# A change to a kernel

A Trainium2 kernel in Tile. Each change is traced through the code before it is run; then its result is given, and at the end why.

## The inputs

From the reference program:

~~~python
D_MODEL = 1024
BATCH = 1
SEQ = 256
DEPTH = 2
CHUNK = 64
N_MIXERS = 2
D_FF = 256 * ((8 * D_MODEL // 3 + 255) // 256)
RMS_EPS = 1e-6
L2_EPS = 1e-6
SC_WIDTH = 3
GDN_HEAD_DIM = 128
GDN_K_HEADS = D_MODEL // 128
GDN_V_HEADS = 2 * GDN_K_HEADS
GDN_KEY_DIM = GDN_K_HEADS * GDN_HEAD_DIM
GDN_VAL_DIM = GDN_V_HEADS * GDN_HEAD_DIM
GDN_CONV_WIDTH = 4
GDN_CONV_DIM = 2 * GDN_KEY_DIM + GDN_VAL_DIM
GDN_IN_DIM = GDN_CONV_DIM + GDN_VAL_DIM + 2 * GDN_V_HEADS
N_SC_LAYERS = (DEPTH + 1) // 2
N_GDN_LAYERS = DEPTH // 2
N_NORMS = 6
DEPTH_2 = 1
NSA_HEADS = 8
NSA_KV_HEADS = 2
NSA_HEAD_DIM = 64
NSA_GROUP = NSA_HEADS // NSA_KV_HEADS
NSA_WIDTH = NSA_HEADS * NSA_HEAD_DIM
CMP_BLOCK = 32
CMP_STRIDE = 16
SLC_BLOCK = 64
SLC_TOPK = 16
WINDOW = 512
Q_BLOCK = 128
FORCE_SCORE = 1e4
NEG_INF = -1e30
RWKV_HEADS = 8
RWKV_HEAD_DIM = 64
RWKV_WIDTH = RWKV_HEADS * RWKV_HEAD_DIM
DECAY_RANK = 64
ICLR_RANK = 64
VRES_RANK = 32
GATE_RANK = 128
LNX_EPS = 1e-5 * RWKV_HEAD_DIM
EPS = 1e-6
def setup_inputs(seed=0):
    out = dict(first_inputs(seed))
    for name, value in second_inputs(seed + 1).items():
        if name != "x":
            out[name + "_2"] = value
    return out
def setup_inputs(seed=0):
    import zlib
    import numpy as np
    out = dict(_drawn_inputs(seed))
    spreads = {}
    factors = {'gdn_dt_bias': 53.976,
     'gdn_norm_w': 4.634,
     'qk_gain_2': 8.0,
     'cmp_pe_2': 7.28,
     'rwkv_w_up_2': 4.495,
     'rwkv_k_k_2': 34.162,
     'rwkv_k_a_2': 3.441,
     'rwkv_ln_w_2': 3.864,
     'rwkv_ln_b_2': 23.71,
     'gdn_a_log': 8.0}
    for name, (base, spread) in spreads.items():
        noise = np.random.default_rng([zlib.crc32(name.encode()), seed]).standard_normal(out[name].shape)
        drawn = base * np.exp(spread * noise) if base else spread * noise
        out[name] = __import__('jax').numpy.asarray(drawn.astype(out[name].dtype))
    for name, factor in factors.items():
        out[name] = (out[name] * factor).astype(out[name].dtype)
    return out
~~~

## The kernel

This version passes the check below. Parts that the changes do not touch are left out, as marked.

~~~python
import heapq
import numpy as np
import concourse.bass as bass
import concourse.bacc as bacc
import concourse.tile as tile
from concourse import mybir
from concourse.bass_utils import run_bass_kernel_spmd
F32 = mybir.dt.float32
F32R = mybir.dt.float32r
U32 = mybir.dt.uint32
AF = mybir.ActivationFunctionType
ALU = mybir.AluOpType
AX = mybir.AxisListType
PSUM = bass.MemoryType.PSUM
P = 128
D = 1024
T = 256
KD = D // P
# ... lines 19 to 30 left out
class Product:
    def __init__(self, name, index, kt, cols, groups=(), rows=None):
        rows = rows or [[(k * P, P)] for k in range(kt)]
        self.kt = kt
        self.cols = [c if isinstance(c, tuple) else (name, index, c, rows) for c in cols]
        self.groups = list(groups) + [1] * (len(cols) - sum(groups))
        self.order = []
        c = 0
        for n in self.groups:
            self.order += [(k, c + i) for k in range(kt) for i in range(n)]
# ... lines 41 to 86 left out
def stream_tiles():
    for s in SEQUENCE:
        p = PRODUCTS[_key(s)]
        for k, c in p.order:
            yield p, k, c
N_TILES = sum(1 for _ in stream_tiles())
N_CHUNKS = -(-N_TILES // CT)
def stream_array(inputs):
    out = np.zeros((N_CHUNKS, P, CT * P), np.float32)
    for i, (p, k, c) in enumerate(stream_tiles()):
        name, index, cols, rows = p.cols[c]
# ... lines 98 to 100 left out
        for r0, h in rows[k]:
            at = s * P
            for c0, width in cols:
# ... lines 104 to 142 left out
for _n, _w, _ in param_parts():
# ... lines 144 to 146 left out
def param_array(inputs):
    return np.concatenate([np.ascontiguousarray(f(inputs), dtype=np.float32) for _, _, f in param_parts()], axis=1)
# ... lines 149 to 174 left out
def const_array():
    return np.concatenate([a for _, a in CONST_PARTS], axis=1).astype(np.float32)
class Staged:
    def __init__(self, *stages):
        self.stages = stages
        self.items = []
    def __call__(self, i, r):
        self.items.append([0, i, r, {}])
        self.advance()
    def advance(self):
        for it in reversed(self.items):
            it[0] += 1
            self.stages[it[0] - 1](it[1], it[2], it[3])
        self.items = [it for it in self.items if it[0] < len(self.stages)]
    def flush(self):
        while self.items:
            self.advance()
class Pace:
    GRAIN = 64
    LATE = {"tensor": 0.0, "vector": 0.13, "scalar": 0.16}
    def __init__(self):
        self.at = dict.fromkeys(("tensor", "vector", "scalar", "gpsimd", "sync"), 0.0)
        self.queue = 0.0
        self.written, self.read = {}, {}
# ... lines 199 to 204 stand in the diff
        name = getattr(t, "tag", None) or t.name
        key = name, ap.offset, ap.ap
        if key not in self.known:
            pitch = t.shape[1:]
            pitch = int(np.prod(pitch)) if len(pitch) else 1
            p0, c0 = divmod(ap.offset, pitch)
            cols = np.array([c0])
            for stride, n in ap.ap[1:]:
                if stride:
                    cols = (cols[:, None] + stride * np.arange(n)).ravel()
            cols = np.unique(cols // self.GRAIN).tolist()
            rows = range(p0 // 32, (p0 + ap.ap[0][1] - 1) // 32 + 1)
            if bass.MemoryType.DRAM in str(getattr(t, "_space", bass.MemoryType.DRAM)) or name.startswith("bank"):
                cols, rows = [0], [0]
            self.known[key] = [(name, r, c) for r in rows for c in cols]
        return self.known[key]
    def when(self, *aps):
        return max([max(self.written.get(g, (0.0, ""))[0], self.read.get(g, (0.0, ""))[0]) for ap in aps for g in self.parts(ap)]) + 0.2
    def price(self, engine, op, out, ins, kw):
        n = 1
        for d in (ins[0] if op == "tensor_reduce" else out).shape[1:]:
            n *= d
        if engine == "tensor":
            return self.columns(op, out, ins)[0] / 2400 + 0.0025
        held = 0.06 if hasattr(kw.get("scale"), "tensor") or hasattr(kw.get("bias"), "tensor") else 0.0
        bank = ins and self.parts(ins[0])[0][0].startswith("bank")
        if engine == "scalar":
            return (0.05 if bank else 0.09) + n * 0.00084 + 1.5 * held + (0.09 if "accum_out" in kw else 0.0)
        if engine == "gpsimd":
# ... lines 234 to 239 left out
    def columns(self, op, out, ins):
        n, m = (int(np.prod(a.shape[1:])) for a in (out, ins[0]))
        if op == "transpose":
            return 2 * n, 2 * n
        if ins[0].dtype == F32R:
# ... lines 245 to 247 left out
        return 4 * max(n, 96 if m > 64 else 64), n * ins[0].shape[0] / (32 if m > 64 else 64)
    def ranks(self):
        n = len(self.nodes)
        before = [[(j, max(late, 0.0)) for j, late in x[2].items()] for x in self.nodes]
        after = [[] for _ in range(n)]
        for i, x in enumerate(before):
            for j, late in x:
                after[j].append((i, late))
        left = [0.0] * n
        for i in range(n - 1, -1, -1):
            left[i] += self.nodes[i][1]
            for j, late in before[i]:
                left[j] = max(left[j], left[i] + late)
        best = None
        order = [-t for t in left]
        for _ in range(ROUNDS):
            start, end = self.schedule(order, before, after, True)
            if best is None or max(end) < best[0]:
                best = max(end), start
            order = [-t for t in self.schedule([-t for t in end], after, before, False)[1]]
        rank = [0] * n
# ... lines 269 to 295 stand in the diff
            start[i], end[i] = t, t + price
            free[e] = end[i]
            for j, late in after[i]:
                can[j] = max(can[j], end[i] + late)
# ... lines 300 to 305 stand in the diff
        for i in sorted(range(len(rank)), key=lambda i: rank[i]):
            e, ins = self.nodes[i][0], self.issued[i].ins
            if e in last:
                tc.add_manual_dep(ins, last[e], mybir.DependencyInfo(mybir.DependencyClass.NoSync, mybir.DependencyReason.DATA),
                                  reason="order")
            last[e] = ins.name
    def node(self, engine, op, out, ins, outs, price):
        i = len(self.nodes)
        before = {}
        def follow(j):
            if j is not None:
# ... lines 317 to 322 stand in the diff
                readers = self.readers.setdefault(g, [])
                if readers and g[0].startswith("bank"):
                    before.setdefault(readers[-1], 0.0 if self.nodes[readers[-1]][0] == engine else 0.2)
                if readers[-1:] != [i]:
                    readers.append(i)
        for ap in outs:
            for g in self.parts(ap):
                follow(self.writer.get(g))
                for j in self.readers.pop(g, ()):
                    if j != i:
                        follow(j)
                self.writer[g] = i
        if engine == "tensor" and out.dtype == F32 and ins and ins[0].dtype == F32R:
            if self.stream is not None and self.stream not in before:
                before[self.stream] = -(1 - ALPHA) * price
            self.stream = i
# ... lines 339 to 344 stand in the diff
            self.at[engine] += 1.3
            before = dict.fromkeys(self.table_users or ([self.load] if self.load is not None else []), 0.0)
            self.load, self.table_users = len(self.nodes), []
            self.nodes.append((engine, 1.3, before, None))
            return
        self.uses_table = op == "activation" and args[2] in (AF.Exp, AF.Ln, AF.Silu, AF.Sigmoid, AF.Tanh)
        aps = [a for a in args if hasattr(a, "tensor")]
        out, ins = aps[0], aps[1:] + [a for n, a in kw.items() if hasattr(a, "tensor") and n != "accum_out"]
        outs = [out] + [a for n, a in kw.items() if n == "accum_out"]
        start = self.at[engine]
        def follow(table, ap):
            t = start
            for g in self.parts(ap):
                at, by = table.get(g, (0.0, engine))
                t = max(t, at + (self.LATE.get(engine, 0.2) if by == engine else 0.2))
            return t
        for ap in ins:
            start = max(start, follow(self.written, ap))
        for ap in outs:
            start = max(start, follow(self.written, ap), follow(self.read, ap) if engine != "tensor" else start)
            if engine == "tensor":
                start = max([start] + [self.read.get(g, (0.0, ""))[0] + 0.2 for g in self.parts(ap)])
        if op == "dma_start":
            price = max(0.45, 4.0 * np.prod([n for _, n in out.ap]) / 360e3)
        else:
            price = self.price(engine, op, out, ins, kw)
        self.node(engine, op, out, ins, outs, price)
        if op == "dma_start":
            self.at[engine] = start + 0.06
            n = 4
            for _, c in out.ap:
                n *= c
            self.queue = max(self.queue, start) + n / 360e3
            end = self.queue + 2.0
            engine = "dma"
        else:
            end = self.at[engine] = start + price
        for ap in ins:
            for g in self.parts(ap):
                if self.read.get(g, (0.0,))[0] < end:
                    self.read[g] = end, engine
        for ap in outs:
            for g in self.parts(ap):
                self.written[g] = end, engine
class Timed:
    def __init__(self, engine, name, pace):
        self.engine, self.name, self.pace = engine, name, pace
    def __getattr__(self, op):
        f = getattr(self.engine, op)
        def issue(*args, **kw):
            self.pace.issue(self.name, op, args, kw)
            i = f(*args, **kw)
            self.pace.issued.append(i)
            return i
        return issue
class Engines:
    def __init__(self, nc):
        self.pace = Pace()
        for n in self.pace.at:
            setattr(self, n, Timed(getattr(nc, n), n, self.pace))
class Chain:
    def __init__(self, steps, banks=(), temps=()):
        self.steps, self.banks, self.temps = steps, banks, temps
# ... lines 408 to 412 left out
    def temp(self):
        self.temp_at += 1
        return self.temps[(self.temp_at - 1) % len(self.temps)]
def alternate(*steps):
    steps = [[s, None] for s in steps]
    while steps:
        for s in list(steps):
            if s[1] is not None:
                yield s[1]
            try:
                s[1] = next(s[0])
            except StopIteration:
                steps.remove(s)
class Streamer:
    def __init__(self, K, n_raw=6, n_split=7):
# ... lines 428 to 436 left out
        self.split = 0
        self.pos = 0
    def load_to(self, n):
        while self.loaded < min(n, N_CHUNKS):
# ... lines 441 to 443 left out
    def split_to(self, n):
        while self.split < min(n, self.n_split):
            i = self.split
# ... lines 447 to 450 left out
            self.nc.scalar.activation(h, r, AF.Copy)
            self.nc.vector.tensor_sub(l, r, h)
            self.split += 1
            if s + ST == CT:
                self.load_to(c + 1 + len(self.raw))
    def split_ahead(self, n):
        at = self.nc.pace.at
        while self.split < min(n, self.n_split) and max(at["vector"], at["scalar"]) < at["tensor"] + IDLE:
            self.split_to(self.split + 1)
    def ready(self):
        i = self.pos // ST
        return self.K.when(self.lo[i % len(self.lo)]) if i < self.split else None
    def next(self):
        c, s = divmod(self.pos, ST)
        self.split_to(c + 1 + min(s, NEAR))
        if s:
            self.split_ahead(c + 1 + self.ahead)
        self.pos += 1
        i = c % len(self.hi)
        return self.hi[i][:, s * P:(s + 1) * P], self.lo[i][:, s * P:(s + 1) * P]
REGIONS = {"a0": 4096, "a1": 4096, "a2": 3072, "fg": 2048}
class Kernel:
    def __init__(self, nc, pool, psum, wstream, params, consts, xt, lowrank, w1, out):
# ... lines 474 to 492 left out
        self.half = pool.tile([P, 4, KD], F32, name="half")
# ... lines 494 to 508 left out
        for i, (a, b) in enumerate(((1, 2), (2, 4), (4, 8))):
# ... lines 510 to 514 left out
        for i, (l, j) in enumerate(((0, 1), (0, 5), (1, 1), (1, 5))):
            nc.vector.tensor_scalar(self.half[:, i], self.gain(l, j), 0.5, None, op0=ALU.mult)
    def region(self, tag, dtype=F32):
        n = self.regions[tag] = self.regions.get(tag, 0) + 1
        return self.pool.tile([P, REGIONS[tag]], dtype, name=f"{tag}_{n}", tag=tag)
    def hidden(self, **kept):
        a = [kept.get(t) or self.region(t, F32R) for t in ("a0", "a1", "a2")]
        slot = lambda n: a[n // 16][:, n % 16 * T:(n % 16 + 1) * T]
# ... lines 523 to 590 left out
    def take(self, *aps):
        b = self.side_bank()
        yield self.when(b, *aps)
        return b
    def dense(self, *args, **kw):
        for _ in self.dense_steps(*args, **kw):
# ... lines 597 to 602 left out
        at = self.nc.pace.at
        live = self.live = list(chains)
# ... lines 605 to 624 left out
    def dense_steps(self, key, x, evac, step, prepare=None, hooks=(), each=None, at_group=None, late=None, banks=7, lead=LEAD, gate=None):
# ... lines 626 to 630 left out
        for g, n in enumerate(p.groups):
            rs = []
            for i in range(n):
                half = (c + i) % step % 2 if n == 1 else 0
# ... lines 635 to 638 left out
            for k in range(p.kt):
# ... lines 640 to 648 left out
                if k < 2 and n == 6:
                    xs = [x(c, k)]
# ... lines 651 to 719 left out
        slot = lambda n: self.arG[:, n * T:(n + 1) * T]
# ... lines 721 to 749 left out
    def gdn(self, prepare, post_gain, then):
        nc = self.nc
        a0, a1, a2 = (self.region(t) for t in ("a0", "a1", "a2"))
        G = self.arG
        kq = a0.rearrange("p (w h t) -> p w h t", w=2, t=T)
        kT, qT = kq[:, 0], kq[:, 1]
        TT = a1.rearrange("p (c h t) -> p c h t", c=2, t=P)
        S1 = a2[:, 0:2048].rearrange("p (h t) -> p h t", t=P)
        vtok = G[:, 0:4096].rearrange("p (c h t) -> p c h t", c=2, t=P)
# ... lines 759 to 762 left out
        M = self.arM
        ktok = M[:, 0:1024].rearrange("p (h t) -> p h t", t=P)
# ... lines 765 to 776 left out
        vs, parts, kept = [], {}, {}
# ... lines 778 to 853 left out
            nc.tensor.matmul(b[:, :16], self.const("before"), g[:, 0], start=True, stop=True)
# ... lines 855 to 870 left out
                    nc.tensor.matmul(b, self.const("before"), gm, start=True, stop=True)
# ... lines 872 to 908 left out
        def scores():
            yield until("decays", 1)
            for q in range(4):
                yield until("norms", q + 1)
                v4 = lambda a: a.rearrange("p (k r) t -> p k r t", r=2)
                for hh in range(2):
# ... lines 915 to 920 left out
                    hs = slice(2 * h, 2 * h + 2)
                    for r in range(2):
                        nc.vector.tensor_mul(qke[:, 2 * h + r], TT[:, :, 2 * h + r], b[:, :, P:])
                    for c in range(2):
                        for r in range(2):
                            n = 2 * h + r
                            nc.vector.scalar_tensor_tensor(TT[:, c, n], TT[:, c, n], beta[:, c, n:n + 1], b[:, c, :P],
                                                           op0=ALU.mult, op1=ALU.mult)
                nc.vector.tensor_mul(v4(qg[:, 4 * q:4 * q + 4]), v4(qg[:, 4 * q:4 * q + 4]),
                                     qT[:, 2 * q:2 * q + 2, None, P:].to_broadcast([P, 2, 2, P]))
        def chain():
# ... lines 932 to 934 left out
            vds, sqs, os = {}, {}, {}
            def values(q):
                hs = slice(4 * q, 4 * q + 4)
                b = yield from heads4(vtok[:, 0, hs], TT[:, 0, hs])
                for h in range(4):
                    nc.tensor.matmul(b[:, h], TT[:, 0, 4 * q + h], vtok[:, 0, 4 * q + h], start=True, stop=True)
                vds[q] = self.side_temp().rearrange("p (h t) -> p h t", h=4)
                nc.vector.tensor_mul(vds[q], b, bc(btail[:, hs], P))
                nc.vector.tensor_mul(vtok[:, 0, hs], b, bc(beta[:, 0, hs], P))
            def state(q):
                hs = slice(4 * q, 4 * q + 4)
                b = yield from heads4(vds[q])
                for k in range(2):
                    nc.tensor.matmul(b[:, 2 * k:2 * k + 2], ktok[:, 2 * q + k], vds[q][:, 2 * k:2 * k + 2], start=True, stop=True)
                nc.scalar.activation(S1[:, hs], b, AF.Copy)
            def carried(q):
                hs = slice(4 * q, 4 * q + 4)
                b = yield from heads4(S1[:, hs])
# ... lines 953 to 956 left out
                nc.vector.tensor_mul(t, b, bc(eG[:, hs], P))
                nc.vector.tensor_sub(vtok[:, 1, hs], vtok[:, 1, hs], t)
            def values1(q):
                hs = slice(4 * q, 4 * q + 4)
                b = yield from heads4(vtok[:, 1, hs], TT[:, 1, hs])
                for h in range(4):
                    nc.tensor.matmul(b[:, h], TT[:, 1, 4 * q + h], vtok[:, 1, 4 * q + h], start=True, stop=True)
                nc.vector.tensor_mul(vtok[:, 1, hs], b, bc(beta[:, 1, hs], P))
            for n in range(7):
                for i, f in enumerate((values, state, carried, values1)):
# ... lines 967 to 971 left out
            for n in range(9):
                if n < 8:
                    k = 2 * n
                    b = os[n] = yield from self.take(vtok[:, 1, k:k + 2])
                    for h in range(2):
                        for c in range(2):
                            r = b[:, h * T + c * P:h * T + (c + 1) * P]
                            nc.tensor.matmul(r, vtok[:, c, k + h], qke[:, k + h, c], start=True, stop=c == 0)
# ... lines 980 to 983 left out
                if n:
# ... lines 985 to 990 left out
                    nc.vector.tensor_mul(ob, os[n - 1], r)
                    nc.vector.scalar_tensor_tensor(ob, ob, self.pcol("gdn_norm", 0), zb, op0=ALU.mult, op1=ALU.mult)
                    nc.scalar.activation(flat(oh[:, k:k + 2]), ob, AF.Copy)
                    nc.vector.tensor_sub(flat(ol[:, k:k + 2]), ob, flat(oh[:, k:k + 2]))
                    for h in range(2):
                        parts[k + h] = oh[:, k + h], ol[:, k + h]
# ... lines 997 to 999 left out
        def side():
            yield from scores()
            tall = TT.rearrange("p c h t -> p (c h) t")
            blk, low, dt = a2[:, 0:1024], a2[:, 1024:2048], a2[:, 2048:3072]
            self.to_blocks(tall, dt, blk)
            for q in range(2):
# ... lines 1006 to 1008 left out
                nc.scalar.activation(ktok[:, 4 * q:4 * q + 4], b.rearrange("p (h t) -> p h t", h=4), AF.Copy)
# ... lines 1010 to 1014 left out
            yield from alternate(*(self.inverse(TT[:, c], dtv[:, 16 * c:16 * c + 16], dv[:, 16 * c:16 * c + 16],
# ... lines 1016 to 1018 left out
            for c in range(2):
                for q in range(4):
                    x = vtok[:, c, 4 * q:4 * q + 4]
# ... lines 1022 to 1029 left out
        def out_ready(g, k):
            if g == 0:
                yield lambda: k in parts
                yield self.when(*parts[k])
        def main():
            yield from self.dense_steps("gdn_in", x, evac, 1, prepare, [lambda: self.stat_now(self.rb)],
                                        banks=lambda g: 7 if g < 3 else 3)
            yield from self.dense_steps("gdn_out", lambda c, k: parts[k], lambda m, r: self.post(m, r[0], post_gain, then), 1,
# ... lines 1038 to 1043 left out
    def to_blocks(self, TT, compact, blk):
        M = TT.shape[1]
        d = compact.rearrange("p (m i) -> p m i", i=32)
        for q in range(4):
            s = slice(32 * q, 32 * q + 32)
            self.nc.scalar.activation(d[s], TT[s, :, s], AF.Copy)
        d = d.rearrange("p m i -> p i m")
        if M == 16:
# ... lines 1052 to 1056 left out
    def invert_blocks(self, blk, low, negated=False):
        nc = self.nc
        A = blk.rearrange("p (j i) -> p j i", i=32)
# ... lines 1060 to 1071 left out
    def inverse(self, TT, dt, d, temps, negated=False):
        nc = self.nc
        M = 16
        temps = iter([temps[i % len(temps)] for i in range(5)])
        sign = 1.0 if negated else -1.0
        x = next(temps).rearrange("p (m t) -> p m t", t=32)
        dn = [next(temps).rearrange("p (m t) -> p m t", t=64) for _ in range(2)]
        px = yield from self.take(TT)
        px = px.rearrange("p (m t) -> p m t", t=32)
        for m in range(M):
            for u in range(2):
                a, b = slice(64 * u, 64 * u + 32), slice(64 * u + 32, 64 * u + 64)
                nc.tensor.matmul(px[b, m], TT[a, m, b], d[a, m], start=True, stop=True)
        for u in range(2):
            b = slice(64 * u + 32, 64 * u + 64)
            nc.scalar.activation(x[b], px[b], AF.Copy)
        for q in range(4):
            s = slice(32 * q, 32 * q + 32)
            nc.scalar.activation(TT[s, :, s], dt[s], AF.Copy)
        for i, t in enumerate(dn):
            ms = slice(8 * i, 8 * i + 8)
            nc.vector.memset(t[0:32, :, 32:64], 0.0)
            nc.vector.tensor_copy(t[0:32, :, 0:32], d[0:32, ms])
            nc.scalar.activation(t[32:64, :, 32:64], d[32:64, ms], AF.Copy)
        py = yield from self.take()
        pd = yield from self.take(x)
        py, pd = (b.rearrange("p (m t) -> p m t", t=32) for b in (py, pd))
        for m in range(M):
            nc.tensor.matmul(pd[32:64, m], dt[32:64, m], x[32:64, m], start=True, stop=True)
        for i, t in enumerate(dn):
            nc.vector.tensor_scalar(t[32:64, :, 0:32], pd[32:64, 8 * i:8 * i + 8], sign, None, op0=ALU.mult)
        for m in range(M):
            for u in range(2):
                a, b = slice(64 * u, 64 * u + 32), slice(64 * u + 32, 64 * u + 64)
                nc.tensor.matmul(py[a, m], x[b, m], dt[b, m], start=True, stop=True)
# ... lines 1107 to 1126 stand in the diff
        G, M, F = self.arG, self.arM, flat4(self.fg)
        ident, heads = self.const("ident"), self.const("heads")
        x = (self.xh, self.xl)
        t256 = lambda a: a.rearrange("p (k t) -> p k t", t=T)
        r_, k_, v_ = t256(G[:, 0:1024]), t256(G[:, 1024:2048]), t256(G[:, 2048:3072])
        wdad = G[:, 3072:3328]
        gd = M[:, 512:768]
        sg = G[:, 3328:4352].rearrange("p (c n) -> p c n", c=2)
        a_ = t256(G[:, 4352:5376])
        SC = G[:, 0:8192].rearrange("p (m w t) -> p m w t", m=16, w=4)
        merge = t256(G[:, 8192:12288])
        KR = A[:, 0:2048].rearrange("p (q c w t) -> p q c w t", q=4, c=2, w=2)
        kt, bt = t256(A[:, 2048:3072]), t256(A[:, 3072:4096])
        lr = A[:, 2048:3072]
        gup = M[:, 0:512]
        tw = M[:, 768:1024]
        vtok = B[:, 0:1024].rearrange("p (c n) -> p c n", c=2)
        ktok, btok = B[:, 1024:1536], B[:, 1536:2048]
# ... lines 1145 to 1147 left out
        U = B[:, 3072:4096].rearrange("p (c n) -> p c n", c=2)
        S = C[:, 0:512].rearrange("p (q n) -> p q n", q=4)
        q_ = t256(C[:, 512:1536])
# ... lines 1151 to 1153 left out
        omu, omk, fs, gl = M[:, 1024:1038], M[:, 1038:1042], M[:, 1042:1050], M[:, 1050:1098]
        kap = M[:, 1098:1099]
        qg = M[:, 1100:1104]
# ... lines 1157 to 1161 left out
        split = {}
        def begin():
# ... lines 1164 to 1166 left out
            nc.vector.tensor_scalar(omu, par("rw_mu"), -1.0, 1.0, op0=ALU.mult, op1=ALU.add)
            nc.vector.tensor_scalar(omk, par("rw_ka"), -1.0, 1.0, op0=ALU.mult, op1=ALU.add)
            nc.vector.tensor_scalar(qg, par("qk_gain"), 0.125, None, op0=ALU.mult)
# ... lines 1170 to 1176 left out
        def s1(i, r, d):
            nc.vector.scalar_tensor_tensor(rw_dst[i], d["s"][:, :T], pc("rw_mu", i), d["y"], op0=ALU.mult, op1=ALU.add)
            done["rw"] = i + 1
        shift = Staged(s0, s1)
        def nsa_evac(i, r):
            if i == 2:
                nc.vector.tensor_mul(gT, r[0][0:24], self.rb[0:24])
            else:
                dst = ([kvc[:, 0], kvc[:, 1], None, ksw[:, 0], ksw[:, 1], vsw[:, 0], vsw[:, 1]] + [q_[:, j] for j in range(4)])[i]
# ... lines 1186 to 1213 left out
        def keys():
# ... lines 1215 to 1217 left out
            m, ad = ALU.mult, ALU.add
            for n in range(7):
                if n < 4:
# ... lines 1221 to 1231 left out
                    nc.scalar.activation(fs[:, 2 * p:2 * p + 1], bv[:, 0, 0, P - 1:P], AF.Copy)
                    nc.scalar.activation(fs[:, 2 * p + 1:2 * p + 2], bv[:, 1, 1, 0:1], AF.Copy)
# ... lines 1234 to 1241 left out
                if 1 < n < 6:
# ... lines 1243 to 1252 left out
                    V.tensor_mul(KR[:, p, :, 1], v2(r_[:, p]), v2(er))
# ... lines 1254 to 1257 left out
                    V.tensor_mul(KR[:, p, :, 0], v2(kn), v2(ea))
# ... lines 1259 to 1273 left out
        def tokens():
            for src, c, dst in ((kt, 0, ktok), (bt, 0, btok), (v_, 0, vtok[:, 0]), (v_, 1, vtok[:, 1])):
# ... lines 1276 to 1278 left out
                nc.scalar.activation(dst, b, AF.Copy)
        def rscores():
            a0 = CCOLS["after"][0]
            mask = self.con.bitcast(U32)[:, a0:a0 + 2 * P][:, None, :].to_broadcast([P, 2, 2 * P])
            for m in range(16):
                nc.gpsimd.memset(SC[:, m], 0.0)
            for c in range(2):
                for h in range(8):
                    p, rs = h // 2, slice(64 * (h % 2), 64 * (h % 2) + 64)
                    b = yield from self.take(bt, kt, KR)
                    rhs = KR[rs, p, c]
                    nc.tensor.matmul(b[:, 0:T], bt[rs, p, c * P:(c + 1) * P], rhs, start=True, stop=True)
                    nc.tensor.matmul(b[:, T:], kt[rs, p, c * P:(c + 1) * P], rhs, start=True, stop=True)
                    nc.vector.copy_predicated(SC[:, 8 * c + h].rearrange("p (a w) t -> p a (w t)", a=2), mask,
                                              b.rearrange("p (a t) -> p a t", a=2))
        def inv():
            blk, low = A[:, 2048:3072], A[:, 3072:4096]
            self.to_blocks(SC[:, :, 0], dt[:, 0:512], blk)
# ... lines 1297 to 1300 left out
            yield from self.inverse(SC[:, :, 0], *(a[:, 0:512].rearrange("p (m t) -> p m t", t=32) for a in (dt, blk)), self.stm[:3], True)
        def rchain():
            nc.vector.memset(S, 0.0)
            f = fs.rearrange("p (q w) -> p q w", w=2)
            hs = [slice(64 * h, 64 * h + 64) for h in range(8)]
            os = [slice(64 * (h % 2), 64 * (h % 2) + 64) for h in range(8)]
            X = self.stm[0:2]
            def given(c):
                b = yield from self.take(SC, vtok)
                for h in range(8):
                    nc.tensor.matmul(b[:, hs[h]], SC[:, 8 * c + h, 2], vtok[:, c, hs[h]], start=True, stop=True)
                nc.scalar.activation(X[c], b, AF.Copy)
            def solve(c):
                b = yield from self.take(X[c])
                for h in range(8):
                    nc.tensor.matmul(b[:, hs[h]], SC[:, 8 * c + h, 0], X[c][:, hs[h]], start=True, stop=True)
                nc.scalar.activation(U[:, c], b, AF.Copy)
# ... lines 1318 to 1339 stand in the diff
            yield from out(0)
            b = yield from self.take(S)
            for h in range(8):
                nc.tensor.matmul(b[:, hs[h]], KR[:, h // 2, 1, 0], S[:, h // 2, os[h]], start=True, stop=True)
            nc.vector.tensor_add(X[1], X[1], b)
            yield from solve(1)
            yield from out(1)
            done["chain"] = 1
        def gnorm():
            r = self.region("a0", F32R)
            h, l = split["rwkv"] = t256(r[:, 0:1024]), t256(r[:, 1024:2048])
            split["nsa"] = t256(r[:, 2048:3072]), t256(r[:, 3072:4096])
            lw = lambda n: par(n)[:, :, None].to_broadcast([P, 4, P])
            for c in range(2):
                cs = slice(c * P, (c + 1) * P)
                y = Y[:, :, cs]
# ... lines 1356 to 1376 left out
                nc.scalar.activation(h[:, :, cs], y, AF.Copy)
# ... lines 1378 to 1390 left out
        gT = M[0:24, 1616:1872]
        cs = M[:, 1616:1856].rearrange("p (c h n) -> p c h n", c=2, h=8)
        sm = self.pad[0][:, 3:]
        hrep = F[:, 1024:1280].rearrange("p (g j n) -> p g j n", g=2, n=32)
        kcn = M[:, 2000:2015]
        hid = sm[0:64, 136:196].rearrange("p (w n) -> p w n", w=2)
        vtk = [self.pad[1 + c][:, 3:].rearrange("p (w d) -> p w d", w=2) for c in range(2)]
        vcm = [self.pad[3 + g][:, 3:].rearrange("p (j d) -> p j d", j=4) for g in range(2)]
        pcm = [a.rearrange("p (h n) -> p h n", n=32) for a in (self.rb2, self.acc)]
        pct = F[:, 1536:2048].rearrange("p (g t) -> p g t", g=2)
        sb = [F[:, 0:768], C[:, 2048:2816]]
        tb = [F[:, 768:1536], M[:, 1104:1872]]
        nsa_temps = [M[:, 1104:1616], F[:, 0:512], F[:, 512:1024]]
        order = [0, 4, 1, 5, 2, 6, 3, 7]
# ... lines 1405 to 1412 left out
        def compress():
            for w in range(2):
# ... lines 1415 to 1417 left out
                for odd in range(2):
                    for g in range(2):
                        r, o = slice(64 * g, 64 * g + 64), slice(64 * odd, 64 * odd + 64)
                        at = src[r, odd:odd + 1]
                        win = bass.AP(tensor=at.tensor, offset=at.offset, ap=[list(at.ap[0]), [2, 16], [16, 15]])
# ... lines 1423 to 1436 left out
            for g in range(2):
                gs = slice(64 * g, 64 * g + 64)
# ... lines 1439 to 1442 left out
            nc.vector.tensor_scalar(kcm, b[:, 0:15], pc("qk_gain", 1), None, op0=ALU.mult)
            nc.vector.memset(hrep, 0.0)
            for g in range(2):
                nc.vector.memset(vcm[g], 0.0)
# ... lines 1447 to 1450 left out
            for g in range(2):
                for j in range(4):
                    js = slice(32 * j, 32 * j + 32)
                    nc.scalar.activation(vcm[g][js, j], b[js, 64 * g:64 * g + 64], AF.Copy)
# ... lines 1455 to 1458 left out
        def norms():
            for need, xx, gs in ((5, ksw, 2), (9, q_[:, 0:2], 0), (11, q_[:, 2:4], 0)):
# ... lines 1461 to 1467 left out
                if gs:
                    for w in range(2):
                        nc.vector.scalar_tensor_tensor(xx[:, w], xx[:, w], pc("qk_gain", gs + w), t[:, w * T:(w + 1) * T],
                                                       op0=ALU.mult, op1=ALU.mult)
                else:
                    nc.vector.scalar_tensor_tensor(flat4(xx), flat4(xx), qg[:, 0:1], t, op0=ALU.mult, op1=ALU.mult)
                if gs:
# ... lines 1475 to 1479 left out
                    for c in range(2):
                        nc.scalar.activation(vtk[c].rearrange("p w d -> p (w d)"), b[:, c * T:(c + 1) * T], AF.Copy)
# ... lines 1482 to 1484 left out
        def compressed():
            for g in range(2):
                gs = slice(64 * g, 64 * g + 64)
                b = yield from self.take(q_, kcn)
                for j in range(4):
                    for c in range(2):
                        nc.tensor.matmul(b[:, (2 * j + c) * 15:(2 * j + c + 1) * 15], q_[gs, j, c * P:(c + 1) * P], kcn[gs],
# ... lines 1492 to 1513 left out
            nc.scalar.activation(pct.rearrange("p g t -> p (g t)"), b, AF.Copy)
        def attention():
# ... lines 1516 to 1519 left out
            parts = lambda s: [s[:, 0:256].rearrange("p (w t) -> p w t", w=2), s[:, 256:768].rearrange("p (w t) -> p w t", w=2)]
            def scores(n):
                h = order[n]
                g, j = h // 4, h % 4
                gs = slice(64 * g, 64 * g + 64)
                b1 = yield from self.take(q_, ksw)
                nc.tensor.matmul(b1, q_[gs, j, P:], ksw[gs].rearrange("p w t -> p (w t)"), start=True, stop=True)
                b0 = yield from self.take()
                nc.tensor.matmul(b0[:, 0:256], q_[gs, j, 0:P], ksw[gs, :, 0:P], start=True, stop=True)
                s0, s1 = parts(sb[n % 2])
# ... lines 1530 to 1537 left out
            def weights(n):
                h = order[n]
                yield self.when(sb[n % 2])
                nc.vector.reciprocal(su[:, h], su[:, h])
                nc.vector.tensor_mul(su[:, h], su[:, h], g3[:, :, h, 1:3])
                v = parts(sb[n % 2])
                for c in range(2):
                    for w in range(2):
                        nc.vector.tensor_scalar(v[c][:, w], v[c][:, w], su[:, h, c, w:w + 1], None, op0=ALU.mult)
            def turned(n):
                s, t = sb[n % 2], tb[n % 2]
                b0 = yield from self.take(s)
                for w in range(2):
                    nc.tensor.transpose(b0[:, w * T:w * T + P], s[:, w * P:(w + 1) * P], ident)
                    nc.tensor.transpose(b0[:, w * T + P:(w + 1) * T], s[:, 256 + w * T:256 + w * T + P], ident)
                nc.scalar.activation(t[:, 0:512], b0, AF.Copy)
                b1 = yield from self.take()
# ... lines 1555 to 1583 stand in the diff
            for i in range(4):
                nc.scalar.activation(h[:, i], q_[:, i], AF.Copy)
                nc.vector.tensor_sub(l[:, i], q_[:, i], h[:, i])
            done["heads"] = 1
        def nsa():
            yield from compress()
            yield from gates()
            yield from norms()
            yield from compressed()
            yield from attention()
        def p0(i, r, d):
            if i < KD:
                nc.vector.tensor_mul(F[:, i * T:(i + 1) * T], r[0], merge[:, i])
            else:
                d["t"] = self.temp()
                nc.vector.tensor_mul(d["t"], r[0], merge[:, i])
        def p1(i, r, d):
            if i >= KD:
                m = i - KD
                nc.vector.tensor_add(d["t"], d["t"], F[:, m * T:(m + 1) * T])
                nc.scalar.activation(self.xh[:, m, :], d["t"], AF.Copy)
# ... lines 1605 to 1607 left out
        def proj_ready(g, k):
            if k == 0 and g in (0, KD):
                name = "rwkv" if g else "heads"
                yield until(name)
                yield self.when(*split["rwkv" if g else "nsa"])
        def add(m, r):
            nc.vector.tensor_add(self.h[:, m, :], self.h[:, m, :], r[0])
        def main():
# ... lines 1616 to 1619 left out
            yield from self.dense_steps("proj", lambda c, k: tuple(a[:, k] for a in split["rwkv" if c >= KD else "nsa"]),
                                        Staged(p0, p1, p2), 1, banks=2, gate=proj_ready)
# ... lines 1622 to 1628 left out
    def conv_ffn(self):
        nc = self.nc
        G = self.arG
# ... lines 1632 to 1637 left out
        def s0(i, r, d):
            d["s"] = [pads[(2 * i + u) % 8] for u in range(2)]
            d["y"] = [ys[(2 * i + u) % 10] for u in range(2)]
            for u in range(2):
# ... lines 1642 to 1644 left out
                else:
                    nc.scalar.activation(d["s"][u][:, 2:], r[u], AF.Copy)
                    src = r[u]
                nc.scalar.activation(d["y"][u], src, AF.Identity, scale=w(2, i + NF * u))
        def tap(j):
            def f(i, r, d):
                for u in range(2):
                    y = d["y"][u]
                    nc.vector.scalar_tensor_tensor(y, d["s"][u][:, j:T + j], w(j, i + NF * u), y, op0=ALU.mult, op1=ALU.add)
# ... lines 1654 to 1656 left out
        def s3(i, r, d):
            nc.vector.tensor_mul(d["y"][0], d["y"][0], d["y"][1])
            nc.scalar.activation(self.hid[i][0], d["y"][0], AF.Copy)
        def s4(i, r, d):
            nc.vector.tensor_sub(self.hid[i][1], d["y"][0], self.hid[i][0])
        done = set()
# ... lines 1663 to 1673 left out
    def run(self):
        half = lambda i: self.half[:, i]
# ... lines 1676 to 1678 left out
        self.swiglu(0, 0, lambda k: self.prepare(k, gain(0, 0)), half(0), gain(0, 2))
        self.short_conv(pre(gain(0, 2)), gain(0, 3), gain(0, 4))
        self.swiglu(0, 1, pre(gain(0, 4)), half(1), gain(1, 0))
        self.swiglu(1, 0, pre(gain(1, 0)), half(2), gain(1, 2))
        kept = self.gdn(pre(gain(1, 2)), gain(1, 3), gain(1, 4))
        self.swiglu(1, 1, pre(gain(1, 4)), half(3), last, **kept)
# ... lines 1685 to 1690 left out
def build(tc, rank, *arrays):
    with tc.tile_pool(name="sb", bufs=1) as pool, tc.tile_pool(name="ps", bufs=1, space=PSUM) as psum:
        k = Kernel(tc.nc, pool, psum, *arrays)
        k.run()
        if rank is None:
            raise Traced(k.nc.pace.ranks())
        k.nc.pace.arrange(tc, rank)
def kernel(**inputs):
    inputs = {k: np.asarray(v) for k, v in inputs.items()}
# ... lines 1700 to 1708 left out
    for _ in range(2):
        nc = bacc.Bacc("TRN2", target_bir_lowering=False, num_devices=1)
        args = [nc.dram_tensor(n, a.shape, F32, kind="ExternalInput").ap() for n, a in arrays.items()]
# ... lines 1712 to 1719 left out
~~~

## The check

Each version is built for the chip and then run in the instruction-level simulator with its race detector on. The run must end, and the outputs must be finite and agree with the reference within bounds. A version can fail by a data race, a semaphore race, a deadlock, NaN or inf, wrong values, a read of memory that it has not written, or a refusal by the build. The simulator fills memory that was never written with NaN and refuses most reads of bytes that still belong to an earlier tile. Tile gives a tile its slot at its first write; tiles of one tag take their slots in the order in which the code first writes them, while other ready work may be reordered; a deadlock over slots is found when the kernel is built. The race detector takes semaphore waits and drains, with what follows from them, as order. Queue order serves between TensorE's matmuls and transposes, except in the row-tile case below; on another engine it does not order a compute instruction's write after an earlier compute instruction's read, whatever the distance. It also counts as data races, when nothing orders them, two engines on one PSUM bank and 32-partition quadrant, reads included; two matmuls from different row tiles of one tiling mode into one bank and quadrant; and two Pool instructions in which different Q7 cores both read or both write the same 16 partitions, the cores being counted from each operand's start partition. A wait on an engine's compute instruction covers its earlier compute instructions. Most reads of SBUF or PSUM bytes last written under another tensor's name are refused, padding included.

## Change 1, to the kernel above

~~~diff
--- before.py
+++ after.py
@@ -199,6 +199,8 @@
         self.issued = []
         self.load, self.table_users = None, []
         self.nodes, self.writer, self.readers, self.stream = [], {}, {}, None
+        self.twins, self.half = {}, None
+        self.current, self.users, self.fresh = {}, {}, {}
         self.known = {}
     def parts(self, ap):
         t = ap.tensor
@@ -269,27 +271,40 @@
         for r, i in enumerate(sorted(range(n), key=lambda i: best[1][i])):
             rank[i] = r
         return rank
-    TICK, BUSY = 10.24 / 3, 3060
+    TICK, BUSY, TWIN = 10.24 / 3, 3060, 0.055
     def schedule(self, order, before, after, forward):
         n = len(self.nodes)
         open_, can, start, end = [len(x) for x in before], [0.0] * n, [0.0] * n, [0.0] * n
         free = dict.fromkeys(self.at, 0.0)
         now, later = {e: [] for e in free}, {e: [] for e in free}
         used = {}
+        twins = self.twins if forward else {j: i for i, j in self.twins.items()}
+        twin = None
         for i in range(n):
             if not open_[i]:
                 heapq.heappush(later[self.nodes[i][0]], (0.0, order[i], i))
         for _ in range(n):
-            t, e = min((free[e] if now[e] else max(free[e], later[e][0][0]), e) for e in free if now[e] or later[e])
-            while later[e] and later[e][0][0] <= t:
-                _, o, i = heapq.heappop(later[e])
-                heapq.heappush(now[e], (o, i))
-            i = heapq.heappop(now[e])[1]
-            _, price, _, cols = self.nodes[i]
+            if twin is not None:
+                i, e, t = twin, "tensor", free["tensor"]
+                if (order[i], i) in now[e]:
+                    now[e].remove((order[i], i))
+                    heapq.heapify(now[e])
+                else:
+                    later[e].remove((can[i], order[i], i))
+                    heapq.heapify(later[e])
+                _, _, _, cols = self.nodes[i]
+                price = self.TWIN
+            else:
+                t, e = min((free[e] if now[e] else max(free[e], later[e][0][0]), e) for e in free if now[e] or later[e])
+                while later[e] and later[e][0][0] <= t:
+                    _, o, i = heapq.heappop(later[e])
+                    heapq.heappush(now[e], (o, i))
+                i = heapq.heappop(now[e])[1]
+                _, price, _, cols = self.nodes[i]
             if e == "tensor" and forward:
                 tick = int(t / self.TICK)
                 if used.get(tick - 1, 0) < self.BUSY:
-                    price = max(price, cols[0] / 1200)
+                    price = max(price, cols[0] / 1200) if twin is None else 2 * price
                 part = min(1.0, ((tick + 1) * self.TICK - t) / price)
                 used[tick] = used.get(tick, 0) + cols[1] * part
                 used[tick + 1] = used.get(tick + 1, 0) + cols[1] * (1 - part)
@@ -300,6 +315,9 @@
                 open_[j] -= 1
                 if not open_[j]:
                     heapq.heappush(later[self.nodes[j][0]], (can[j], order[j], j))
+            twin = twins.get(i) if twin is None else None
+            if twin is not None and (open_[twin] or can[twin] > end[i]):
+                twin = None
         return start, end
     def arrange(self, tc, rank):
         last = {}
@@ -317,6 +335,20 @@
                 e = self.nodes[j][0]
                 late = self.LATE.get(engine, 0.2) if e == engine else 1.3 if e == "sync" else 0.2
                 before[j] = max(before.get(j, 0.0), late)
+        for ap in [*ins, *outs]:
+            tag = (getattr(ap.tensor, "tag", None) or "").split("_sb")[0]
+            if tag in REGIONS:
+                if self.current.get(tag) != ap.tensor.name:
+                    self.current[tag], self.users[tag] = ap.tensor.name, [self.users.get(tag, [[], []])[1], []]
+                    self.fresh[tag] = set()
+                old, users = self.users[tag]
+                if users[-1:] != [i]:
+                    users.append(i)
+                parts = set(self.parts(ap)) - self.fresh[tag]
+                if parts:
+                    self.fresh[tag] |= parts
+                    for j in old:
+                        follow(j)
         for ap in ins:
             for g in self.parts(ap):
                 follow(self.writer.get(g))
@@ -339,6 +371,14 @@
         if engine == "scalar" and self.uses_table:
             before.setdefault(self.load, 0.0)
             self.table_users.append(i)
+        if engine == "tensor":
+            half = None
+            if op == "matmul" and ins[0].dtype == F32 and out.ap[0][1] <= 64:
+                half = out.offset // out.ap[0][0] // 64
+                if self.half is not None and self.half[1] == 1 - half:
+                    self.twins[self.half[0]] = i
+                    half = None
+            self.half = None if half is None else (i, half)
         self.nodes.append((engine, price, before, self.columns(op, out, ins) if engine == "tensor" else None))
     def issue(self, engine, op, args, kw):
         if op == "preload_act_table_set":
@@ -1107,20 +1147,20 @@
         for u in range(2):
             a, b = slice(64 * u, 64 * u + 32), slice(64 * u + 32, 64 * u + 64)
             nc.scalar.activation(TT[a, :, b], py[a], AF.Copy, scale=sign)
-        xs = []
+        halves = slice(64, 128), slice(0, 64)
+        px = yield from self.take(TT[0:64], *dn)
+        px = px.rearrange("p (m t) -> p m t", t=64)
+        for m in range(M):
+            nc.tensor.matmul(px[halves[m % 2], m // 2], TT[0:64, m, 64:128], dn[m // 8][0:64, m % 8], start=True, stop=True)
+        xs = [next(temps).rearrange("p (m t) -> p m t", t=64) for _ in range(2)]
         for i in range(2):
-            px = yield from self.take(TT[0:64], dn[i])
-            px = px.rearrange("p (m t) -> p m t", t=64)
-            for m in range(8):
-                nc.tensor.matmul(px[64:128, m], TT[0:64, 8 * i + m, 64:128], dn[i][0:64, m], start=True, stop=True)
-            xs.append(next(temps).rearrange("p (m t) -> p m t", t=64))
-            nc.scalar.activation(xs[i][64:128], px[64:128], AF.Copy)
+            nc.scalar.activation(xs[i][64:128], px[halves[i]], AF.Copy)
+        py = yield from self.take(*xs)
+        py = py.rearrange("p (m t) -> p m t", t=64)
+        for m in range(M):
+            nc.tensor.matmul(py[halves[1 - m % 2], m // 2], xs[m % 2][64:128, m // 2], TT[64:128, m, 64:128], start=True, stop=True)
         for i in range(2):
-            py = yield from self.take(xs[i])
-            py = py.rearrange("p (m t) -> p m t", t=64)
-            for m in range(8):
-                nc.tensor.matmul(py[0:64, m], xs[i][64:128, m], TT[64:128, 8 * i + m, 64:128], start=True, stop=True)
-            nc.vector.tensor_scalar(TT[0:64, 8 * i:8 * i + 8, 64:128], py[0:64], sign, None, op0=ALU.mult)
+            nc.vector.tensor_scalar(TT[0:64, i::2, 64:128], py[halves[1 - i]], sign, None, op0=ALU.mult)
     def mixer2(self, prepare):
         nc = self.nc
         A, B, C = (self.region(r) for r in ("a0", "a1", "a2"))
@@ -1318,22 +1358,24 @@
             def out(c):
                 b = yield from self.take(U[:, c], S)
                 b = b.rearrange("p (q n) -> p q n", q=4)
-                for h in range(8):
-                    r = b[os[h], h // 2]
-                    nc.tensor.matmul(r, vtok[:, c, hs[h]], SC[:, 8 * c + h, 3], start=True, stop=False)
-                    nc.tensor.matmul(r, U[:, c, hs[h]], SC[:, 8 * c + h, 1], start=False, stop=not c)
-                    if c:
-                        nc.tensor.matmul(r, S[:, h // 2, os[h]], KR[:, h // 2, 1, 1], start=False, stop=True)
+                for p in range(4):
+                    for h in (2 * p, 2 * p + 1):
+                        nc.tensor.matmul(b[os[h], p], vtok[:, c, hs[h]], SC[:, 8 * c + h, 3], start=True, stop=False)
+                    for h in (2 * p, 2 * p + 1):
+                        nc.tensor.matmul(b[os[h], p], U[:, c, hs[h]], SC[:, 8 * c + h, 1], start=False, stop=not c)
+                    for h in (2 * p, 2 * p + 1) if c else ():
+                        nc.tensor.matmul(b[os[h], p], S[:, p, os[h]], KR[:, p, 1, 1], start=False, stop=True)
                 nc.scalar.activation(Y[:, :, c * P:(c + 1) * P], b, AF.Copy)
             yield from given(0)
             yield from given(1)
             yield from solve(0)
             b = yield from self.take(U[:, 0], ktok, btok)
             b = b.rearrange("p (q n) -> p q n", q=4)
-            for h in range(8):
-                o = os[h]
-                nc.tensor.matmul(b[o, h // 2, o], ktok[:, hs[h]], vtok[:, 0, hs[h]], start=True, stop=False)
-                nc.tensor.matmul(b[o, h // 2, o], btok[:, hs[h]], U[:, 0, hs[h]], start=False, stop=True)
+            for p in range(4):
+                for h in (2 * p, 2 * p + 1):
+                    nc.tensor.matmul(b[os[h], p, os[h]], ktok[:, hs[h]], vtok[:, 0, hs[h]], start=True, stop=False)
+                for h in (2 * p, 2 * p + 1):
+                    nc.tensor.matmul(b[os[h], p, os[h]], btok[:, hs[h]], U[:, 0, hs[h]], start=False, stop=True)
             for j in range(2):
                 o = slice(64 * j, 64 * j + 64)
                 nc.vector.tensor_mul(S[o, :, o], b[o, :, o], f[o, :, 0:1].to_broadcast([64, 4, 64]))
@@ -1555,29 +1597,26 @@
                 for w in range(2):
                     nc.tensor.transpose(b1[:, w * P:(w + 1) * P], s[:, 256 + w * T + P:256 + (w + 1) * T], ident)
                 nc.scalar.activation(t[:, 512:768], b1[:, 0:256], AF.Copy)
-            def out(n):
-                h = order[n]
-                g, j = h // 4, h % 4
-                t = tb[n % 2]
-                o = slice(64 * g, 64 * g + 64)
-                p0 = t[:, 0:512].rearrange("p (w t) -> p w t", w=2)
-                p1 = t[:, 512:768].rearrange("p (w t) -> p w t", w=2)
-                b = yield from self.take(t, pct)
-                r = b[o, 0:T]
-                nc.tensor.matmul(r, vcm[g][:, j], pct[:, g], start=True, stop=False)
+            def out(j):
+                b = yield from self.take(*tb, pct)
+                os = [slice(64 * g, 64 * g + 64) for g in range(2)]
+                for g, o in enumerate(os):
+                    nc.tensor.matmul(b[o, 0:T], vcm[g][:, j], pct[:, g], start=True, stop=False)
                 for w in range(2):
-                    nc.tensor.matmul(r, vtk[0][:, w, o], p0[:, w], start=False, stop=False)
+                    for g, o in enumerate(os):
+                        nc.tensor.matmul(b[o, 0:T], vtk[0][:, w, o], tb[g][:, w * T:(w + 1) * T], start=False, stop=False)
                 for w in range(2):
-                    nc.tensor.matmul(b[o, P:T], vtk[1][:, w, o], p1[:, w], start=False, stop=w == 1)
-                nc.scalar.activation(q_[o, j], r, AF.Copy)
+                    for g, o in enumerate(os):
+                        nc.tensor.matmul(b[o, P:T], vtk[1][:, w, o], tb[g][:, 512 + w * P:512 + (w + 1) * P], start=False, stop=w == 1)
+                nc.scalar.activation(q_[:, j], b[:, 0:T], AF.Copy)
             for n in range(8 + 2):
                 if n < 8:
                     yield from scores(n)
+                if n > 2 and n % 2:
+                    yield from out(n // 2 - 1)
                 if 0 < n < 9:
                     yield from weights(n - 1)
                     yield from turned(n - 1)
-                if n > 1:
-                    yield from out(n - 2)
             yield until("chain")
             yield lambda: "nsa" in split
             h, l = split["nsa"]
~~~

### Trace

1. The diff, in order.
 - `Pace.__init__` gains `twins`, `half`, `current`, `users`, `fresh`. These are Python state with no chip memory.
 - `schedule` can issue a twin TensorE node straight after its partner, at price `TWIN`.
 - `node` adds edges from users of a region's previous tile (tags a0, a1, a2, fg), and records twins.
 - `inverse`: two px banks and two py banks become one of each, with even m and odd m in opposite 64-partition halves.
 - `rchain`: `out(c)` and the state product are reordered in pairs of heads.
 - `attention`: `out(n)` becomes `out(j)` for two heads in one bank, and its place in the loop moves.

2. Twin removal from the heaps. Can `remove` miss? A node is pushed when `open_` reaches 0, with the `can` value of that moment. All its predecessors are then scheduled, so `can` is final and `(can[i], order[i], i)` matches; initial nodes use 0.0, which is also their `can`. The remaining case is a twin already scheduled before its partner. `parts` maps any bank to one part, so the second writer of a bank follows `self.writer` and cannot go first. A pair over two banks from independent chains would lack that edge. Any intervening F32R matmul, transpose or wider matmul sets `self.half` to None, and within each printed pair the bank is one. The orders that the chain driver gives stand in omitted lines, so a cross-bank pair is possible but not shown.

3. Does a twin break dependency order? It needs `open_[twin]` zero and `can[twin] <= end[i]`, and it starts at `free["tensor"]`, which is `end[i]`. Prices are positive, so starts sorted into ranks keep every edge. In the backward pass the map is inverted and the same test holds. The NoSync chain in `arrange` therefore stays consistent with `before`.

4. Region edges. With the first tile, `old` is `[]`. When the name changes, `old` becomes the user list of the preceding tile, and each new part follows those users. Could `follow(i)` index the node being built? That needs one instruction touching the old and new tile of one tag. With `bufs=1` such an instruction would need both tiles alive in one slot, and no printed instruction does it. All edges point to lower indices, so no cycle arises, and they only strengthen the order that slots already need.

5. `inverse`, indices. `halves` = (64:128, 0:64).
 - px, m=0: partitions 64:128, slot 0. m=1: partitions 0:64, slot 0. m=7: 0:64, slot 3, rhs `dn[0][0:64, 7]`. m=15: 0:64, slot 7, rhs `dn[1][0:64, 7]`. Eight slots of 64 fp32 are 2048 bytes, one bank.
 - `xs[0][64:128]` takes px 64:128, the even m; `xs[1][64:128]` takes px 0:64, the odd m.
 - py, m=0: `xs[0][64:128, 0]` into 0:64. m=15: `xs[1][64:128, 7]` into 64:128.
 - The last copies: i=0 writes TT 0::2 from `py[0:64]`; i=1 writes 1::2 from `py[64:128]`. Shape [64, 8, 64] on both sides. Parity agrees everywhere.

6. `inverse`, has_written and row tiles. Each matmul has start and stop both True, so clearing bits of earlier columns destroys no data. All px matmuls contract rows 0:64 and all py matmuls rows 64:128, in separate takes. No bank and quadrant holds two row tiles without an evacuation between, and a reused bank waits for its readers under the tile dependencies. The PSUM page's collision rule between row tiles is not met.

7. `inverse`, temps. The RWKV call passes `self.stm[:3]`: x = t0, dn = t1, t2, xs = t0, t1. `xs[1]` shares t1 with dn[0], but in rows 64:128, where dn[0] has rows 0:64. Are dn[0]'s readers finished? The ScalarE copy reads the px bank that all sixteen matmuls wrote, the last reads of dn among them. Only rows 64:128 of xs are written and only those are read.

8. Shifted partitions: ScalarE reads px 0:64 and writes SBUF 64:128, and VectorE reads py 64:128 and writes TT 0:64. Starts are 0 and 64, one input each, fp32. The Trainium skill on VectorE says a changed start quadrant only holds an instruction; it states no prohibition. The stepped slice `i::2` is an ordinary free-dimension step of two blocks.

9. `out(c)` of `rchain`. For p=0: start h=0 in quadrants 0-1, start h=1 in quadrants 2-3, accumulate h=0, accumulate h=1, then the S terms when c=1. According to the Trainium skill on PSUM, `first_mm` clears the bank only on the written quadrants, so h=1's start leaves h=0's bits set. At p=1 the starts clear bits of p=0, whose sums are complete. p=3 ends alike. All contract 128 rows, so one row tile serves.

10. State product. `b[os[h], p, os[h]]` follows the same pattern: both ktok starts, then both btok additions, on disjoint quadrants. The readers `b[o, :, o]` touch exactly the written diagonal blocks.

11. Attention `out(j)`. `order` = 0,4,1,5,2,6,3,7: n=2j is g=0 in `tb[0]`, n=2j+1 is g=1 in `tb[1]`. Calls: n=3 gives out(0), n=5 out(1), n=7 out(2), n=9 out(3). turned(0), turned(1) ran at n=1, 2; turned(2), which rewrites `tb[0]`, runs at n=3 after out(0). At n=9 turned(6) and turned(7) ran at n=7 and n=8. All eight heads are covered.

12. Does out(j) overwrite a query still needed? It writes `q_[:, j]` for both groups. scores(2j) and scores(2j+1) read it, the later at n=2j+1, while out(j) comes at n=2j+3. The compressed scores precede `attention`. The slices `w*T:(w+1)*T` and `512+w*P` equal the former rearranged views. The g=1 start clears quadrants 2-3 only, so g=0 keeps its bits; later groups accumulate on bits set over columns 0:T. The copy reads 128 partitions, all written.

13. Weighing. Every traced product keeps its operands, and every reordered accumulation keeps disjoint quadrants. `xs[1]` shares dn[0]'s tile in other rows, and the px evacuation follows all sixteen matmuls. Residual risk lies in an unseen cross-bank twin that would make `remove` fail at build. The forecast is a pass.

Verdict before the run: it passes the check (chance of passing: 80 in 100).

### Result

The version passed the check.

## Why change 1 passed

A near version deadlocked:

~~~text
DeadlockException: Deadlock detected!
Tile a0_8_14937 (needed by I-15393, InstActivation from kernel.py::421) is waiting for a slot of tag 'a0' of pool 'sb' (bufs=1); all of that tag's slots are held by a0_7_13170.
If the tiles on a line above must be live at the same time, raise bufs= for their tag or give some of them another tag.
  line 1738, in kernel: with tile.TileContext(nc) as tc:
~~~

From that version to this one:

~~~diff
--- before.py
+++ after.py
@@ -201,4 +201,5 @@
         self.nodes, self.writer, self.readers, self.stream = [], {}, {}, None
         self.twins, self.half = {}, None
+        self.current, self.users, self.fresh = {}, {}, {}
         self.known = {}
     def parts(self, ap):
@@ -335,4 +336,18 @@
                 late = self.LATE.get(engine, 0.2) if e == engine else 1.3 if e == "sync" else 0.2
                 before[j] = max(before.get(j, 0.0), late)
+        for ap in [*ins, *outs]:
+            tag = (getattr(ap.tensor, "tag", None) or "").split("_sb")[0]
+            if tag in REGIONS:
+                if self.current.get(tag) != ap.tensor.name:
+                    self.current[tag], self.users[tag] = ap.tensor.name, [self.users.get(tag, [[], []])[1], []]
+                    self.fresh[tag] = set()
+                old, users = self.users[tag]
+                if users[-1:] != [i]:
+                    users.append(i)
+                parts = set(self.parts(ap)) - self.fresh[tag]
+                if parts:
+                    self.fresh[tag] |= parts
+                    for j in old:
+                        follow(j)
         for ap in ins:
             for g in self.parts(ap):
~~~

The risky place is the order that `schedule` fixes and `arrange` imposes. Each engine gets a NoSync chain in rank order. Tags such as `a0` have one slot, so the next `a0` tile can take it only once all users of the previous one are done.

`parts` keys SBUF by the tensor's `tag` or name. The near version's message names two tiles of tag `a0`, `a0_7_13170` holding the slot and `a0_8_14937` waiting, with I-15393, an InstActivation, needing the latter. Without edges from the old tile's users, the ranks can put an instruction on the new tile ahead of one that still uses the old tile. Readers and writers of the same 64-column grain are linked already, but accesses to other columns or partitions are not, while the slot covers the whole tile. The chain then waits on itself.

The differing lines close this: when `self.current.get(tag) != ap.tensor.name`, the earlier users become `old`, and each newly touched part runs `for j in old: follow(j)`. Every first touch of a part therefore ranks after all of the old tile's users. The slot rule comes from the message and the stated Tile behaviour; the exact instruction that still held the slot is not printed, so the pairing is likely only.

On a chip. No chip run of this version is shown, and a pass in the simulator leaves that open.

The trace in hindsight. Step 4 is the deciding step, but it undersells the hunk. "they only strengthen the order that slots already need" is true, yet the trace never says that, without these edges, the rank order can contradict the slots, which is the near version's deadlock. Step 3 is incomplete on the same point: "The NoSync chain in `arrange` therefore stays consistent with `before`" holds, but `before` without the new edges omits the slot waits. Step 2 rested on left-out lines for a cross-bank twin; the pass shows that no such `remove` failure stopped this build. The counts in steps 5 and 11 recount correctly: eight slots of 64 fp32 make 2048 bytes, and `out(0)` to `out(3)` fall at n = 3, 5, 7, 9.

To carry over. When a kernel imposes its own per-engine order over tags with one slot, check that its dependency model orders every user of the old tile before the first touches of the new one, including accesses to different columns.
